# A change to a kernel

A Trainium2 kernel in raw Bass. Each change is traced through the code before it is run; then its result is given, and at the end why.

## The inputs

From the reference program:

~~~python
D_MODEL = 1024
BATCH = 1
SEQ = 512
DEPTH = 1
CHUNK = 64
POOL_WIDTH = 512
POOL_WINDOWS = (2, 4, 8, 16)
POOL_GROUPS = len(POOL_WINDOWS)
POOL_GROUP_DIM = POOL_WIDTH // POOL_GROUPS
MLSTM_WIDTH = 1024
MLSTM_HEADS = 4
MLSTM_HEAD_DIM = MLSTM_WIDTH // MLSTM_HEADS
CONV_WIDTH = 4
N_BRANCHES = 2
SPLITS = (POOL_WIDTH,
          POOL_WIDTH + MLSTM_WIDTH,
          POOL_WIDTH + 2 * MLSTM_WIDTH,
          POOL_WIDTH + 3 * MLSTM_WIDTH,
          POOL_WIDTH + 3 * MLSTM_WIDTH + 2 * MLSTM_HEADS)
IN_COLS = SPLITS[-1] + N_BRANCHES * D_MODEL
N_EXPERTS = 32
TOP_K = 4
D_FF = D_MODEL
SWIGLU_ALPHA = 1.702
SWIGLU_LIMIT = 7.0
EXPERT_BLOCK = 128
LN_EPS = 1e-5
DEEPNORM_ALPHA = (2.0 * DEPTH) ** 0.25
DEEPNORM_BETA = (8.0 * DEPTH) ** -0.25
kernel_name = 'hybrid_pool_mlstm_moe_encoder'
~~~

The reference program's inputs, by name, type and shape:

~~~text
x: float32 [1, 512, 1024]
ln0_g: float32 [1024]
ln0_b: float32 [1024]
w_in: float32 [1, 1024, 5640]
conv_w: float32 [1, 4, 1024]
conv_b: float32 [1, 1024]
w_q: float32 [1, 4, 256, 256]
w_k: float32 [1, 4, 256, 256]
b_if: float32 [1, 8]
mh_gain: float32 [1, 1024]
w_pool: float32 [1, 4, 128, 128]
b_pool: float32 [1, 512]
ls_pool: float32 [1, 512]
w_branch_pool: float32 [1, 512, 1024]
w_branch_mlstm: float32 [1, 1024, 1024]
w_out: float32 [1, 1024, 1024]
ln1_g: float32 [1, 1024]
ln1_b: float32 [1, 1024]
w_router: float32 [1, 1024, 32]
b_router: float32 [1, 32]
w_e1: float32 [1, 32, 1024, 2048]
b_e1: float32 [1, 32, 2048]
w_e2: float32 [1, 32, 1024, 1024]
b_e2: float32 [1, 32, 1024]
ln2_g: float32 [1, 1024]
ln2_b: float32 [1, 1024]
~~~

## The kernel

This version passes the check below. Parts that the changes do not touch are left out, as marked.

~~~python
from contextlib import ExitStack
import concourse.bass as bass
from concourse import mybir
F32 = mybir.dt.float32
U32 = mybir.dt.uint32
I32 = mybir.dt.int32
ALU = mybir.AluOpType
ACT = mybir.ActivationFunctionType
X_AXIS = mybir.AxisListType.X
P = 128
BANK = 512
def build_program(nc, A, out):
    _, S, D = A["x"].shape
    NT = S // P
    KD = D // P
    _, TAPS, MW = A["conv_w"].shape
    _, H, DH, _ = A["w_q"].shape
    _, PG, PGD, _ = A["w_pool"].shape
    PW = PG * PGD
    _, _, E = A["w_router"].shape
    FF = A["w_e2"].shape[2]
    KF = FF // P
    MC = MW // P
    CHANNEL_ROWS = (TAPS + 2) * MC + 2 * PG
    EC = DH // P
    TOPK = 4
    LN_EPS = 1e-5
    DEEP_ALPHA = 2.0 ** 0.25
    GLU_ALPHA = 1.702
    GLU_LIMIT = 7.0
    COL_P, COL_U, COL_V, COL_O = 0, PW, PW + MW, PW + 2 * MW
    COL_IF = PW + 3 * MW
    COL_G = COL_IF + 2 * H
    PANEL = 2 * P
    RING = 4
    WINDOWS = [2 ** (g + 1) for g in range(PG)]
    PAD = WINDOWS[-1]
    CPAD = TAPS - 1
    UST = S + CPAD + 1
    PST = S + PAD
    VW = DH + 1
    W_COLS = NT * S - P * NT * (NT - 1) // 2
    CAP = P
    ROUNDS = S // CAP
    N_ITER = ROUNDS * E
    NO_TOKEN = 1 << 20
    CG = 4
    TB = P // CG
    NB = CAP // TB
    HW_ = 2 * FF // CG
    YW = D // CG
    assert DH == PANEL and HW_ == BANK and NT == 4 and KD == 8
    w_in = A["w_in"][0]
    w_in_k = w_in.rearrange("(k p) n -> p k n", p=P)
    x_rows = A["x"][0]
    out_rows = out[0]
    x1_dram = nc.dram_tensor("x1_rows", (S, D), F32, kind="Internal").ap()
    y_dram = nc.dram_tensor("expert_rows", (S, TOPK, D), F32, kind="Internal").ap()
    y_quarters = y_dram.rearrange("t k (g n) -> (t k g) n", g=CG)
    with ExitStack() as ctx:
        def sb(name, cols, dt=F32, parts=P):
            return ctx.enter_context(nc.sbuf_tensor(name, [parts, cols], dt))
        def sem(name):
            return ctx.enter_context(nc.semaphore(name))
        X0 = sb("X0", NT * D)
        gain = sb("ln_gain", D)
        bias = sb("ln_bias", D)
        W1_COLS, W2_COLS = KD * 2 * FF, KF * D
        XT_AT = D
        B1_AT = XT_AT + KD * CAP
        B2_AT = B1_AT + 2 * FF
        HID_AT = B2_AT + D
        HID_COLS = NB * HW_ // 2
        Y_AT = HID_AT + 5 * HID_COLS
        REST_COLS = max(Y_AT + NB * YW, RING * KD * PANEL + MC * S)
        big = sb("big", W1_COLS + W2_COLS + P)
        rest = sb("rest", REST_COLS)
        gate_area = sb("gate_area", KD * S)
        P1 = sb("P1", NT * S)
        hn = sb("hn", NT * DH)
        ident = sb("ident", P)
        tri = sb("tri", P)
        tri_strict = sb("tri_strict", P)
        ones = sb("ones", BANK)
        head_sel = sb("head_sel", H * P)
        chan_rows = sb("chan_rows", P)
        chan = sb("chan", 64)
        gate_b = sb("gate_b", 2)
        m_line = sb("m_line", S)
        cols = sb("gate_cols", NT * 2 * H)
        wif = sb("w_if", KD * 2 * H)
        inv_cnt = sb("inv_cnt", PAD)
        stat = sb("stat", 96)
        wr = sb("w_router_sb", KD * E)
        br = sb("b_router_sb", E)
        top = sb("top", NT * 8)
        topi = sb("topi", NT * 8, U32)
        topf = sb("topf", NT * TOPK)
        gatew = sb("gatew", NT * TOPK)
        gsum = sb("gsum", 2 * NT)
# ... lines 101 to 110 left out
        blocks = m_line[:, 0:ROUNDS * E].bitcast(I32)
        def cut(t, at, *shape):
            n = 1
            for s in shape:
                n *= s
            v = t[:, at:at + n]
            if len(shape) == 2:
                return v.rearrange("p (a b) -> p a b", a=shape[0])
            if len(shape) == 3:
                return v.rearrange("p (a b c) -> p a b c", a=shape[0], b=shape[1])
            return v
        U_AT = KD * S
        V_AT = U_AT + MC * UST
        MIX_AT = V_AT + NT * H * VW
        P_AT = MIX_AT + PG * S
        Q_AT = P_AT + PG * PST
        K_AT = Q_AT + EC * S
        QK_AT = Q_AT + PG * S
        TMP_AT = QK_AT + 2 * H * EC * DH
        SIG_O_AT = TMP_AT + W_COLS
        assert SIG_O_AT + S <= W1_COLS + W2_COLS + P and P_AT + KD * D <= TMP_AT
        UC_AT = RING * KD * PANEL
        MERGE_ROWS = 2 * KD + PG + MC
        X0v = cut(X0, 0, NT, D)
        h0T = cut(big, 0, KD, S)
        uT = cut(big, U_AT, MC, UST)
        hnT = uT
        v_sb = cut(big, V_AT, NT, H, VW)
# ... lines 139 to 141 left out
        pool_w = cut(big, Q_AT, PG, S)
        qT = cut(big, Q_AT, EC, S)
        kT = cut(big, K_AT, EC, S)
        wqk = cut(big, QK_AT, 2 * H, EC, DH)
        wtmp = cut(big, TMP_AT, W_COLS)
        wout = cut(big, P_AT, KD, D)
        sig = cut(big, TMP_AT, 2, 2 * BANK)
        sig_o = [gate_area[:, MERGE_ROWS * P:MERGE_ROWS * P + S], big[:, SIG_O_AT:SIG_O_AT + S]]
        ring = cut(rest, 0, RING, KD, PANEL)
        ucT = cut(rest, UC_AT, MC, S)
        mergedT = ucT
        merge_w = [cut(gate_area, 0, MERGE_ROWS, P), cut(rest, 0, MERGE_ROWS, P)]
        x1T = [cut(rest, HID_AT + KD * P * b, KD, P) for b in range(2)]
        Pm = [P0, cut(P1, 0, NT, S)]
        hnv = cut(hn, 0, NT, DH)
        m_row = m_line[0:H, :]
        tile_stats = cut(stat, 0, NT, 16)
        var_all, rstd_all, newton_all = (tile_stats[:, :, c:c + 1] for c in (13, 14, 15))
        SLOTS_AT = N_ITER + 2
        FLOAT_AT = SLOTS_AT + NB * N_ITER
        SPREAD_AT = FLOAT_AT + N_ITER
        IOTA_AT = SPREAD_AT + NB * P
# ... lines 164 to 172 left out
        F_AT = 32
# ... lines 174 to 191 left out
        aT = cut(rest, HID_AT + 4 * HID_COLS, NB, 2, P)
        yS = cut(rest, Y_AT, NB, YW)
        gate_diag = place_oh
        yg = big[:, 0:NT * TOPK * D].rearrange("p (i k n) -> p i k n", i=NT, k=TOPK)
        ps = ctx.enter_context(nc.psum_tensor("ps", [P, 8, BANK], F32))
        x_landed = [sem(f"x_landed{i}") for i in range(NT)]
        ln_landed = sem("ln_landed")
        small_landed = sem("small_landed")
        wif_landed = sem("wif_landed")
        wpool_landed = sem("wpool_landed")
        wqk_landed = sem("wqk_landed")
        wout_landed = sem("wout_landed")
        router_landed = sem("router_landed")
        ring_landed = [sem(f"ring_landed{i}") for i in range(RING)]
        merge_landed = [sem(f"merge_landed{i}") for i in range(2)]
        pool_step = sem("pool_step")
        pool_mark = sem("pool_mark")
        consts_made = sem("consts_made")
        pads_made = sem("pads_made")
        dve_step = sem("dve_step")
        act_step = sem("act_step")
        h0_ready = sem("h0_ready")
        var_ready = sem("var_ready")
        rstd_ready = sem("rstd_ready")
        h0_tr = sem("h0_tr")
        h0T_ready = sem("h0T_ready")
        chan_tr = sem("chan_tr")
        chan_ready = sem("chan_ready")
        if_done = sem("if_done")
# ... lines 221 to 225 left out
        gemm_done = sem("gemm_done")
# ... lines 227 to 300 left out
        PANELS = ([("v", COL_V + PANEL * n, n) for n in range(H)]
# ... lines 302 to 304 left out
        V_ORDER = [NT * (h0 + h) + i for h0 in range(0, H, 2) for i in range(NT) for h in range(2)]
# ... lines 306 to 312 left out
        at = {what: n for n, what in enumerate(order)}
        PANEL_LAST = ([("v", NT * n + NT - 1) for n in range(H)] + [("p", 2 * n + 1) for n in range(PW // PANEL)]
                      + [("u", 2 * n + 1) for n in range(MW // PANEL)] + [("o", 2 * n + 1) for n in range(MW // PANEL)])
        S_AT = [(2, 0), (3, 0), (4, 0), (4, 256)]
        NORM0, NORM_H = 0, NT
        NORM1 = NORM_H + H
        NORM2 = NORM1 + NT
        W_AT = [S * j - P * j * (j - 1) // 2 for j in range(NT)]
        block = ctx.enter_context(nc.Block())
        @block.sync
        def _(sp):
            for i in range(NT):
                sp.dma_start(X0v[:, i, :], x_rows[P * i:P * (i + 1), :]).then_inc(x_landed[i], 16)
                if i == 0:
                    sp.dma_start(gain[:], A["ln0_g"].rearrange("(a d) -> a d", a=1).broadcast_to([P, D])).then_inc(ln_landed, 16)
                    sp.dma_start(bias[:], A["ln0_b"].rearrange("(a d) -> a d", a=1).broadcast_to([P, D])).then_inc(ln_landed, 16)
            for n, (_, c0, _) in enumerate(PANELS):
                if n >= RING:
                    sp.wait_ge(gemm_done, at[PANEL_LAST[n - RING]] + 1)
                sp.dma_start(ring[:, n % RING], w_in_k[:, :, c0:c0 + PANEL]).then_inc(ring_landed[n % RING], 16)
                if n == 1:
                    sp.dma_start(chan_rows[0:TAPS * MC, :], A["conv_w"][0].rearrange("t (c p) -> (t c) p", p=P)).then_inc(small_landed, 16)
                    r0 = TAPS * MC
                    for name, n in (("conv_b", MC), ("mh_gain", MC), ("b_pool", PG), ("ls_pool", PG)):
                        sp.dma_start(chan_rows[r0:r0 + n, :], A[name][0].rearrange("(c p) -> c p", p=P)).then_inc(small_landed, 16)
                        r0 += n
                    for j in range(2):
                        sp.dma_start(gate_b[F_AT * j:F_AT * j + H, j:j + 1], A["b_if"][0, H * j:H * (j + 1)].rearrange("(h a) -> h a", a=1)).then_inc(small_landed, 16)
                    sp.dma_start(wrv, A["w_router"][0].rearrange("(k p) e -> p k e", p=P)).then_inc(router_landed, 16)
                    sp.dma_start(br[:], A["b_router"][0:1, :].broadcast_to([P, E])).then_inc(router_landed, 16)
                    sp.dma_start(cut(wif, 0, KD, 2 * H), w_in_k[:, :, COL_IF:COL_IF + 2 * H]).then_inc(wif_landed, 16)
                if n == 3:
                    sp.wait_ge(h0_ready, NT)
                    sp.dma_start(gain[:], A["ln1_g"].broadcast_to([P, D])).then_inc(ln1_landed, 16)
                    sp.dma_start(bias[:], A["ln1_b"].broadcast_to([P, D])).then_inc(ln1_landed, 16)
                if n == 5:
                    sp.dma_start(cut(wpool, 0, PG, PGD), A["w_pool"][0].rearrange("g c d -> c g d")).then_inc(wpool_landed, 16)
                if n == 7:
                    for h in range(H):
                        for j, name in enumerate(("w_q", "w_k")):
                            sp.dma_start(wqk[:, 2 * h + j], A[name][0, h].rearrange("(c p) e -> p c e", p=P)).then_inc(wqk_landed, 16)
            w_bp = A["w_branch_pool"][0].rearrange("(k p) n -> p k n", p=P)
            w_bm = A["w_branch_mlstm"][0].rearrange("(k p) n -> p k n", p=P)
            for m in range(KD):
# ... lines 357 to 359 left out
                if m == 1:
                    sp.wait_ge(gemm_done, at[("o", MC - 1)] + 1)
                if m >= 2:
                    sp.wait_ge(y_done, m - 1)
# ... lines 364 to 370 left out
                if m == 1:
                    sp.wait_ge(gemm_done, len(order))
                    sp.dma_start(wout, A["w_out"][0].rearrange("(k p) n -> p k n", p=P)).then_inc(wout_landed, 16)
            sp.wait_ge(merged_ready, KD)
            def load_w1(it, e, first=False):
                for k in range(KD):
                    if not first:
                        sp.wait_ge(w1_used, KD * it - KD + k + 1)
                    elif k == KD - 1:
                        sp.wait_ge(wo_done, 2 * NT)
                    sp.dma_start(W1[:, k, :], A["w_e1"][0, e, P * k:P * (k + 1), :]).then_inc(w1_landed[k], 16)
            def load_w2(it, e, first=False):
                for k in range(KF // 2):
                    if not first:
                        sp.wait_ge(w2_used, (KF // 2) * it - KF // 2 + k + 1)
                    sp.dma_start(W2[:, k], A["w_e2"][0, e, 2 * P * k:2 * P * (k + 1), :].rearrange("(a p) n -> p a n", p=P)).then_inc(w2_landed[k], 16)
# ... lines 387 to 395 left out
            for i in range(NT):
                sp.wait_ge(out_ready, i + 1)
                sp.dma_start(out_rows[P * i:P * (i + 1), :], X0v[:, i, :]).then_inc(out_stored, 16)
            sp.wait_ge(out_stored, 16 * NT)
        @block.gpsimd
        def _(pool):
            n_step = [0]
            def step(ins):
                n_step[0] += 1
                ins.then_inc(pool_step, 1)
                pool.wait_ge(pool_step, n_step[0])
# ... lines 407 to 411 left out
            nc.gpsimd.memset(pT[:, :, 0:PAD], 0.0).then_inc(pads_made, 1)
            nc.gpsimd.memset(v_sb[:, :, :, DH:VW], 1.0).then_inc(pads_made, 1)
            step(nc.gpsimd.memset(tri[:], 1.0))
            step(nc.gpsimd.memset(tri_strict[:], 1.0))
# ... lines 416 to 430 left out
            for g in range(PG):
# ... lines 432 to 444 left out
                step(nc.gpsimd.tensor_scalar(pool_w[:, g, w:S], pool_w[:, g, w:S], 1.0 / w, None, ALU.mult))
                nc.gpsimd.tensor_tensor(pool_w[:, g, :], pool_w[:, g, :], pT[:, g, PAD:PST], ALU.subtract).then_inc(pooled_ready, 1)
            pool.wait_ge(pv_done, H * NT)
            step(nc.gpsimd.iota(iota_row, pattern=[[1, P]], base=0, channel_multiplier=0, allow_small_or_imprecise_dtypes=True))
# ... lines 449 to 453 left out
            pool.wait_ge(wo_done, 2 * NT)
            nc.gpsimd.memset(rest[:, B1_AT:HID_AT], 0.0).then_inc(bias_zeroed, 1)
            step(nc.gpsimd.memset(xg, 0.0))
            pool.wait_ge(x1_stored, 16 * NT)
            pool.wait_ge(tables_ready, 1)
            def own_wait():
                pool.sem_inc(pool_mark, 1)
            def gather(it, first=False):
                if not first:
                    pool.wait_ge(x_tr, it)
                    own_wait()
                nc.gpsimd.tensor_copy(idx[:], idx_table[:, bass.ds(it, 1)]).then_inc(idx_ready, 1)
                pool.wait_ge(idx_ready, it + 1)
                own_wait()
                pool.indirect_dma_start(out=xg, out_offset=None, in_=x1_dram,
                                        in_offset=bass.IndirectOffsetOnAxis(ap=idx[:, 0:1], axis=0),
                                        bounds_check=S - 1, oob_is_err=False).then_inc(xg_landed, 16)
            def scatter(it):
                pool.wait_ge(y_ready, it + 1)
                own_wait()
                nc.gpsimd.tensor_copy(slot[:], slot_table[:, bass.ds(it * NB - NB, NB)]).then_inc(slot_ready, 1)
                pool.wait_ge(slot_ready, it)
                own_wait()
                for b in range(NB):
                    pool.indirect_dma_start(out=y_quarters, out_offset=bass.IndirectOffsetOnAxis(ap=slot[:, b:b + 1], axis=0),
                                            in_=yS[:, b, :], in_offset=None,
                                            bounds_check=S * TOPK * CG - 1, oob_is_err=False).then_inc(y_stored, 16)
# ... lines 481 to 491 left out
            for i in range(NT):
                pool.wait_ge(yg_landed[i], 16)
                row = yg[:, i, TOPK - 1, :]
                step(nc.gpsimd.tensor_scalar(row, row, gatew[:, TOPK * i + TOPK - 1:TOPK * (i + 1)], None, ALU.mult))
                nc.gpsimd.tensor_tensor(X0v[:, i, :], X0v[:, i, :], row, ALU.add).then_inc(fourth_added, 1)
        @block.scalar
        def _(act):
            n_step = [0]
            def step(ins):
                n_step[0] += 1
                ins.then_inc(act_step, 1)
                act.wait_ge(act_step, n_step[0])
            def rstd(n):
                s0 = 16 * (n % 4)
                act.wait_ge(var_ready, n + 1)
                step(act.activation(stat[:, s0 + 14:s0 + 15], stat[:, s0 + 13:s0 + 14], ACT.Ln))
                act.activation(stat[:, s0 + 14:s0 + 15], stat[:, s0 + 14:s0 + 15], ACT.Exp, scale=-0.5).then_inc(rstd_ready, 1)
            def take(what, dst, func=ACT.Copy, scale=1.0):
                n = at[what]
                act.wait_ge(gemm_done, n + 1)
                act.activation(dst, ps[:, n % 2, 0:dst_cols(dst)], func, scale=scale).then_inc(gemm_out, 1)
            def dst_cols(dst):
                return dst.shape[-1]
            def take_h0T(i):
                act.wait_ge(h0_tr, i + 1)
                b = 4 + 2 * (i % 2)
                act.activation(h0T[:, :, P * i:P * (i + 1)], ps[:, b:b + 2, :].rearrange("p b (c t) -> p (b c) t", t=P), ACT.Copy).then_inc(h0T_ready, 1)
            def take_v(n):
                take(("v", V_ORDER[n]), v_sb[:, V_ORDER[n] % NT, V_ORDER[n] // NT, 0:DH])
            rstd(NORM0)
            take_h0T(0)
            rstd(NORM0 + 1)
            act.wait_ge(pads_made, 3)
            for i in range(NT):
                take_v(2 * i)
                if i + 1 < NT:
                    if i + 2 < NT:
                        rstd(NORM0 + i + 2)
                    take_h0T(i + 1)
                else:
                    act.wait_ge(chan_tr, 1)
                    act.activation(chan[:, 0:CHANNEL_ROWS], ps[:, 3, 0:CHANNEL_ROWS], ACT.Copy).then_inc(chan_ready, 1)
                take_v(2 * i + 1)
            for n in range(2 * NT, H * NT):
                take_v(n)
            act.wait_ge(if_done, 2)
            act.wait_ge(small_landed, 16 * 7)
            step(act.activation(t0_row, ps[F_AT:F_AT + H, 3, :], ACT.Abs, bias=gate_b[F_AT:F_AT + H, 1:2]))
            step(act.activation(t0_row, t0_row, ACT.Exp, scale=-1.0))
            act.activation(t0_row, t0_row, ACT.Ln, bias=1.0).then_inc(log_ready, 1)
            for g in range(PG):
                take(("p", g), pT[:, g, PAD:PST])
            act.wait_ge(tot_ready, 1)
            act.activation(em_row, em_row, ACT.Exp, scale=-1.0).then_inc(em_ready, 1)
            def silu(c):
                act.wait_ge(conv_ready, c + 1)
                act.activation(ucT[:, c, :], ucT[:, c, :], ACT.Silu).then_inc(silu_ready, 1)
# ... lines 549 to 553 left out
            def head_qk(h):
                for e in range(EC):
                    take(("qk", 2 * EC * h + e), qT[:, e, :], scale=float(DH) ** -0.5)
                for e in range(EC):
                    take(("qk", 2 * EC * h + EC + e), kT[:, e, :])
            def head_exp(h):
                for j in range(NT):
                    act.wait_ge(arg_ready, NT * h + j + 1)
                    w = wtmp[:, W_AT[j]:W_AT[j] + S - P * j]
                    act.activation(w, w, ACT.Exp, scale=-1.0).then_inc(w_ready, 1)
            def take_tr(h):
                for c in range(EC):
                    take(("tr", EC * h + c), hnT[:, EC * h + c, 0:S])
# ... lines 567 to 570 left out
            for h in range(H):
# ... lines 572 to 581 left out
                step(act.activation(rstd_all, var_all, ACT.Ln))
                act.activation(rstd_all, rstd_all, ACT.Exp, scale=-0.5).then_inc(rstd_ready, 1)
            take_tr(H - 1)
            for m in range(KD):
# ... lines 586 to 606 left out
            def take_xT(it1):
                act.wait_ge(x_tr, it1)
                act.activation(xT.rearrange("p c b t -> p c t b"), ps[:, 6:8, :].rearrange("p a (c t b) -> p (a c) t b", t=TB, b=NB), ACT.Copy).then_inc(xT_ready, 1)
            def take_actT(it):
                act.wait_ge(act_tr, it)
                act.activation(rest[:, HID_AT + 4 * HID_COLS:Y_AT], ps[:, 6:8, :].rearrange("p b t -> p (b t)"), ACT.Copy).then_inc(actT_ready, 1)
            def glu_sigmoid(it1):
                act.wait_ge(glu_ready, it1)
                act.activation(sS, gS, ACT.Sigmoid, scale=GLU_ALPHA).then_inc(sig_ready, 1)
            def load_b1(e):
                act.dma_start(b1_raw[0:P:TB, :],
                              A["b_e1"][0, bass.ds(e, 1), :].rearrange("a (g n) -> (a g) n", g=CG)).then_inc(b1_landed, 16)
            def load_b2(e):
                act.dma_start(b2_raw[0:P:TB, :],
                              A["b_e2"][0, bass.ds(e, 1), :].rearrange("a (g n) -> (a g) n", g=CG)).then_inc(b2_landed, 16)
# ... lines 622 to 629 left out
            act.wait_ge(x1_stored, 16 * NT)
            act.activation(X0[:], X0[:], ACT.Copy, scale=DEEP_ALPHA).then_inc(x1_scaled, 1)
            with act.Fori(1, n_it) as it:
                take_actT(it)
# ... lines 634 to 648 left out
        def _(dve):
            n_step = [0]
            def step(ins):
                n_step[0] += 1
                ins.then_inc(dve_step, 1)
                dve.wait_ge(dve_step, n_step[0])
            n_norm = [0]
            def piece_statistics(n, a, src):
                s0 = 16 * (n % 4)
                step(nc.vector.bn_stats(stat[:, s0 + 6 * a:s0 + 6 * a + 6], src))
            def close_statistics(n, pieces):
                s0 = 16 * (n % 4)
                step(nc.vector.bn_aggr(stat[:, s0 + 12:s0 + 14], stat[:, s0:s0 + 6 * pieces]))
                nc.vector.tensor_scalar(stat[:, s0 + 13:s0 + 14], stat[:, s0 + 13:s0 + 14], LN_EPS, None, ALU.add).then_inc(var_ready, 1)
            def statistics(n, src, width):
                pieces = max(1, width // BANK)
                w = width // pieces
                for a in range(pieces):
                    piece_statistics(n, a, src[:, w * a:w * (a + 1)])
                close_statistics(n, pieces)
            def newton(n):
                s0 = 16 * (n % 4)
                var, y, q = stat[:, s0 + 13:s0 + 14], stat[:, s0 + 14:s0 + 15], stat[:, s0 + 15:s0 + 16]
                dve.wait_ge(rstd_ready, n + 1)
                step(nc.vector.scalar_tensor_tensor(out=q, in0=y, scalar=var, in1=y, op0=ALU.mult, op1=ALU.mult))
                step(nc.vector.tensor_scalar(q, q, -0.5, 1.5, ALU.mult, ALU.add))
                step(nc.vector.tensor_tensor(y, y, q, ALU.mult))
                return y
            def layer_norm_center(n, t):
                s0 = 16 * (n % 4)
                step(nc.vector.scalar_tensor_tensor(out=t, in0=t, scalar=stat[:, s0 + 12:s0 + 13], in1=gain[:], op0=ALU.subtract, op1=ALU.mult))
            def layer_norm_scale(n, t, done):
                y = newton(n)
                nc.vector.scalar_tensor_tensor(out=t, in0=t, scalar=y, in1=bias[:], op0=ALU.mult, op1=ALU.add).then_inc(done, 1)
            for i in range(NT):
                dve.wait_ge(x_landed[i], 16)
                t = X0v[:, i, :]
                statistics(NORM0 + i, t, D)
                if i == 0:
                    dve.wait_ge(ln_landed, 32)
                layer_norm_center(NORM0 + i, t)
                layer_norm_scale(NORM0 + i, t, h0_ready)
            dve.wait_ge(if_done, 2)
            dve.wait_ge(small_landed, 16 * 7)
            dve.wait_ge(log_ready, 1)
            step(nc.vector.tensor_scalar(t1_row, ps[F_AT:F_AT + H, 3, :], gate_b[F_AT:F_AT + H, 1:2], 0.0, ALU.add, ALU.min))
            step(nc.vector.tensor_tensor(t1_row, t1_row, t0_row, ALU.subtract))
            dve.wait_ge(consts_made, 2)
            step(nc.vector.tensor_tensor_scan(f_row, ones[F_AT:F_AT + H, 0:S], t1_row, 0.0, ALU.mult, ALU.add))
            step(nc.vector.scalar_tensor_tensor(out=a_row, in0=ps[0:H, 2, :], scalar=gate_b[0:H, 0:1], in1=f_row, op0=ALU.add, op1=ALU.subtract))
            step(nc.vector.tensor_tensor_scan(m_row, ones[0:H, 0:S], a_row, 0.0, ALU.mult, ALU.max))
            nc.vector.tensor_tensor(em_row, f_row, m_row, ALU.add).then_inc(tot_ready, 1)
            dve.wait_ge(chan_ready, 1)
            r_b, r_g, r_bp, r_ls = TAPS * MC, (TAPS + 1) * MC, (TAPS + 2) * MC, (TAPS + 2) * MC + PG
            for c in range(MC):
                dve.wait_ge(gemm_out, at[("u", c)] + 1)
                for j in range(TAPS):
                    src = uT[:, c, j:j + S]
# ... lines 707 to 722 left out
            def head_args(h):
                dve.wait_ge(mb_done, h + 1)
                for j in range(NT):
                    if h >= 1:
                        dve.wait_ge(p_ready, NT * (h - 1) + j + 1)
                    nc.vector.tensor_scalar(wtmp[:, W_AT[j]:W_AT[j] + S - P * j], ps[:, 5, P * j:S], colv[:, j, h:h + 1], 0.0,
                                            ALU.subtract, ALU.max).then_inc(arg_ready, 1)
            def head_p(h):
                if h >= 2:
                    dve.wait_ge(pv_done, NT * (h - 1))
                dve.wait_ge(sc_done, h + 1)
                for j in range(NT):
                    dve.wait_ge(w_ready, NT * h + j + 1)
                    w = wtmp[:, W_AT[j]:W_AT[j] + S - P * j]
                    step(nc.vector.tensor_tensor(w[:, 0:P], w[:, 0:P], tri[:], ALU.mult))
                    b, c0 = S_AT[j]
                    nc.vector.tensor_tensor(Pm[h % 2][:, j, P * j:S], ps[:, b, c0:c0 + S - P * j], w, ALU.mult).then_inc(p_ready, 1)
            def head_norm(h):
                for i in range(NT):
# ... lines 742 to 747 left out
                    if h >= 1 and i == 0:
                        dve.wait_ge(gemm_done, at[("tr", EC * h - 1)] + 1)
                    nc.vector.tensor_scalar(hnv[:, i, :], acc_ps[:, 0:DH], stat[:, 65:66], None, ALU.mult).then_inc(num_read, 1)
                    dve.wait_ge(num_read, n + 1)
                    step(nc.vector.bn_stats(tile_stats[:, i, 0:6], hnv[:, i, :]))
# ... lines 753 to 762 left out
            def head_out(h):
                for c in range(EC):
                    m = EC * h + c
                    dve.wait_ge(gemm_out, at[("tr", m)] + 1)
                    dve.wait_ge(gemm_out, at[("o", m)] + 1)
                    nc.vector.scalar_tensor_tensor(out=hnT[:, m, 0:S], in0=hnT[:, m, 0:S], scalar=chan[:, r_g + m:r_g + m + 1],
                                                   in1=sig_o[c], op0=ALU.mult, op1=ALU.mult).then_inc(hout_ready, 1)
# ... lines 770 to 789 left out
            def top_experts(i):
                lg = logits[:, E * i:E * (i + 1)]
                dve.wait_ge(logits_done, i + 1)
                step(nc.vector.tensor_tensor(lg, ps[:, 6, E * i:E * (i + 1)], br[:], ALU.add))
                step(nc.vector.max(topv[:, i, :], lg))
                step(nc.vector.max_index(topiv[:, i, :], topv[:, i, :], lg))
                step(nc.vector.tensor_copy(tf[:, i, :], topiv[:, i, 0:TOPK]))
                step(nc.vector.tensor_tensor(oh[:, i], experts.broadcast_to([P, TOPK, E]),
                                             tf[:, i, :].rearrange("p (k a) -> p k a", a=1).broadcast_to([P, TOPK, E]), ALU.is_equal))
                nc.vector.tensor_reduce(mask[:, E * i:E * (i + 1)].rearrange("p (e a) -> p e a", a=1), oh[:, i].rearrange("p k e -> p e k"),
                                        X_AXIS, ALU.add).then_inc(mask_ready, 1)
# ... lines 801 to 869 left out
            def spread_b1(it1):
                dve.wait_ge(b1_landed, 16 * it1)
                nc.vector.memset(stat[:, 68:69], 0.0)
                nc.vector.stream_shuffle(b1_all, b1_raw, same_lane).then_inc(b1_spread, 1)
            def spread_b2(it):
                dve.wait_ge(y_ready, it)
                dve.wait_ge(b2_landed, 16 * it)
                nc.vector.memset(stat[:, 69:70], 0.0)
                nc.vector.stream_shuffle(b2_all, b2_raw, same_lane).then_inc(b2_spread, 1)
# ... lines 879 to 896 left out
            def take_y(it, first=False):
                dve.wait_ge(w2_used, it * (KF // 2))
                dve.wait_ge(b2_spread, it)
                if not first:
                    dve.wait_ge(y_stored, 16 * NB * it - 16 * NB)
                nc.vector.tensor_tensor(yS, ps[:, 4:6, :].rearrange("p a (b n) -> p (a b) n", n=YW),
                                        b2_all.rearrange("p (a n) -> p a n", a=1).broadcast_to([P, NB, YW]), ALU.add).then_inc(y_ready, 1)
            nc.vector.memset(stat[:, 66:67], 0.0).then_inc(y_ready, 1)
            for n in range(TOPK * NT):
                i, k = n // TOPK, n % TOPK
                nc.vector.tensor_scalar(gate_diag[:, n, :], ident[:], gw[:, i, k:k + 1], None, ALU.mult).then_inc(diags_ready, 1)
            spread_b1(1)
            swiglu(1, first=True)
# ... lines 910 to 935 left out
        @block.tensor
        def _(pe):
            mm = nc.tensor.matmul
            pe.wait_ge(consts_made, 2)
            def bank_for(n):
                if n >= 2:
                    pe.wait_ge(gemm_out, n - 1)
                return n % 2
            def h0_transposes(i):
                pe.wait_ge(h0_ready, i + 1)
                if i >= 2:
                    pe.wait_ge(h0T_ready, i - 1)
                b = 4 + 2 * (i % 2)
                for k in range(KD):
                    last = nc.tensor.transpose(ps[:, b + k // 4, P * (k % 4):P * (k % 4 + 1)], X0v[:, i, P * k:P * (k + 1)], ident[:])
                last.then_inc(h0_tr, 1)
            def v_product(n):
                i, h = V_ORDER[n] % NT, V_ORDER[n] // NT
                pe.wait_ge(ring_landed[h], 16)
                b = bank_for(n)
                for k in range(KD):
                    last = mm(ps[:, b, 0:DH], h0T[:, k, P * i:P * (i + 1)], ring[:, h, k, :], start=(k == 0), stop=(k == KD - 1))
                last.then_inc(gemm_done, 1)
            h0_transposes(0)
            for i in range(NT):
                pe.wait_ge(h0T_ready, i + 1)
                v_product(2 * i)
                if i + 1 < NT:
                    h0_transposes(i + 1)
                else:
                    pe.wait_ge(small_landed, 16 * 7)
                    nc.tensor.transpose(ps[:, 3, 0:CHANNEL_ROWS], chan_rows[0:CHANNEL_ROWS, :], ident[0:CHANNEL_ROWS, 0:CHANNEL_ROWS]).then_inc(chan_tr, 1)
                v_product(2 * i + 1)
            for n in range(2 * NT, H * NT):
                v_product(n)
            pe.wait_ge(wif_landed, 16)
            pe.wait_ge(chan_ready, 1)
            wifv = cut(wif, 0, KD, 2 * H)
            for k in range(KD):
                for j in range(2):
                    last = mm(ps[F_AT * j:F_AT * j + H, 2 + j, :], wifv[:, k, H * j:H * (j + 1)], h0T[:, k, :], start=(k == 0), stop=(k == KD - 1))
                    if k == KD - 1:
                        last.then_inc(if_done, 1)
            n_out = H * NT
            for n in range(H, H + PW // PANEL + MW // PANEL):
                pe.wait_ge(ring_landed[n % RING], 16 * (n // RING + 1))
                slot = ring[:, n % RING]
                for c in range(2):
                    b = bank_for(n_out)
                    for k in range(KD):
                        last = mm(ps[:, b, :], slot[:, k, P * c:P * (c + 1)], h0T[:, k, :], start=(k == 0), stop=(k == KD - 1))
                    last.then_inc(gemm_done, 1)
                    n_out += 1
                if n == H + PW // PANEL + MW // PANEL - 1:
                    pe.wait_ge(tot_ready, 1)
                    pe.wait_ge(em_ready, 1)
                    for i in range(NT):
                        for j, r in enumerate((a_row, em_row)):
                            last = nc.tensor.transpose(ps[:, 2, 2 * H * i + H * j:2 * H * i + H * (j + 1)], r[:, P * i:P * (i + 1)], ident[0:H, 0:H])
                    last.then_inc(rows_tr, 1)
                    pe.wait_ge(wpool_landed, 16)
                    wpv = cut(wpool, 0, PG, PGD)
                    for g in range(PG):
                        pe.wait_ge(pooled_ready, g + 1)
                        mm(ps[:, 4 + g, :], wpv[:, g, :], pool_w[:, g, :], start=True, stop=True).then_inc(mix_done, 1)
            def head_qk(h):
                if h == 0:
# ... lines 1003 to 1005 left out
                for j in range(2):
                    for e in range(EC):
                        b = bank_for(n)
                        for c in range(EC):
                            last = mm(ps[:, b, :], wqk[:, 2 * h + j, c, P * e:P * (e + 1)], ucT[:, EC * h + c, :], start=(c == 0), stop=(c == EC - 1))
                        last.then_inc(gemm_done, 1)
                        n += 1
                if h >= 1:
                    pe.wait_ge(arg_ready, NT * h)
                else:
                    pe.wait_ge(mixT_ready, PG)
                mm(ps[:, 5, :], cut(head_sel, 0, H, P)[0:H, h, :], m_row, start=True, stop=True).then_inc(mb_done, 1)
                pe.wait_ge(gemm_out, n)
                if h >= 1:
# ... lines 1020 to 1027 left out
            def head_pv(h):
                for i in range(NT):
                    n = NT * h + i
                    pe.wait_ge(p_ready, n + 1)
                    if n >= 2:
                        pe.wait_ge(num_read, n - 1)
                    for j in range(i + 1):
                        last = mm(ps[:, 6 + n % 2, 0:VW], Pm[h % 2][:, j, P * i:P * (i + 1)], v_sb[:, j, h, :], start=(j == 0), stop=(j == i))
                    last.then_inc(pv_done, 1)
            def head_tr(h):
                pe.wait_ge(hn_ready, NT * (h + 1))
                for c in range(EC):
                    b = bank_for(at[("tr", EC * h + c)])
                    for i in range(NT):
                        last = nc.tensor.transpose(ps[:, b, P * i:P * (i + 1)], hnv[:, i, P * c:P * (c + 1)], ident[:])
                    last.then_inc(gemm_done, 1)
            def branch_gates(m):
                gb = 2 if m % 2 == 0 else 6
# ... lines 1046 to 1056 left out
            def pool_product(m):
                if m == 0:
                    pe.wait_ge(mixT_ready, PG)
                    pe.wait_ge(p_ready, H * NT)
                for k in range(PG):
                    mm(ps[:, 4 if m % 2 == 0 else 0, :], merge_w[m % 2][:, 2 * KD + k, :], mixT[:, k, :], start=(k == 0), stop=(k == PG - 1))
            def mlstm_product(m):
                if m == 0:
                    pe.wait_ge(hout_ready, MC)
                for k in range(MC):
                    last = mm(ps[:, 5 if m % 2 == 0 else 1, :], merge_w[m % 2][:, 2 * KD + PG + k, :], hnT[:, k, 0:S], start=(k == 0), stop=(k == MC - 1))
                last.then_inc(y_done, 1)
# ... lines 1069 to 1096 left out
            def w_out_product(i, n, logits_of=None):
                if i >= 2:
                    pe.wait_ge(wo_read, 2 * (i - 2) + n + 1)
                for k in range(KD):
                    if k == KD // 2 and logits_of is not None:
                        router_logits(logits_of)
                    if i == 0 and n == 0:
                        pe.wait_ge(merged_ready, k + 1)
                    last = mm(ps[:, 2 + 2 * (i % 2) + n, :], mergedT[:, k, P * i:P * (i + 1)], wout[:, k, BANK * n:BANK * (n + 1)], start=(k == 0), stop=(k == KD - 1))
                last.then_inc(wo_done, 1)
            def x1_transposes(i):
                pe.wait_ge(x1_ready, i + 1)
                if i >= 1:
                    pe.wait_ge(x1T_ready, i)
                for k in range(KD):
                    last = nc.tensor.transpose(ps[:, k // 4, P * (k % 4):P * (k % 4 + 1)], X0v[:, i, P * k:P * (k + 1)], ident[:])
                last.then_inc(x1_tr, 1)
            def router_logits(i):
                pe.wait_ge(x1T_ready, i + 1)
                if i >= 1:
                    pe.wait_ge(mask_ready, i)
                for k in range(KD):
                    last = mm(ps[:, 6, E * i:E * (i + 1)], x1T[i % 2][:, k, :], wrv[:, k, :], start=(k == 0), stop=(k == KD - 1))
                last.then_inc(logits_done, 1)
            def ranks(i):
                pe.wait_ge(mask_ready, i + 1)
                if i >= 1:
                    pe.wait_ge(rank_read, i)
                for j in range(i + 1):
                    last = mm(ps[:, 7, E * i:E * (i + 1)], tri_strict[:] if j == i else ones[:, 0:P], mk[:, j, :], start=(j == 0), stop=(j == i))
                last.then_inc(rank_done, 1)
            def slots(i):
                for n in range(TOPK * i, TOPK * (i + 1)):
                    pe.wait_ge(pos_ready, 2 * n + 2)
                    last = mm(ps[:, 2, 0:N_ITER], place_oh[:, n, :], iter_oh[:, n, :], start=(n == 0), stop=(n == TOPK * NT - 1))
                return last
# ... lines 1133 to 1157 left out
            def x_transposes(it1):
                pe.wait_ge(xg_landed, 16 * it1)
                for k in range(KD):
                    last = nc.tensor.transpose(ps[:, 6 + k // 4, P * (k % 4):P * (k % 4 + 1)], xg[:, P * k:P * (k + 1)], ident[:])
                last.then_inc(x_tr, 1)
            def fc1_block(b, k0, used=False):
                for k in range(k0, k0 + 2):
                    for g in range(CG):
                        last = mm(ps[TB * g:TB * (g + 1), b, :], xT[:, k, b, :], W1[:, k, HW_ * g:HW_ * (g + 1)],
                                  start=(k == 0), stop=(k == KD - 1))
                    if used:
                        last.then_inc(w1_used, 1)
            def fc1_rows(it1, blocks, k0):
                for k in range(k0, k0 + 2):
                    pe.wait_ge(w1_landed[k], 16 * it1)
                with pe.If(blocks > 2):
                    with pe.If(blocks > 3):
                        fc1_block(3, k0)
                    fc1_block(2, k0)
                with pe.If(blocks > 1):
                    fc1_block(1, k0)
                fc1_block(0, k0, used=True)
            def act_transposes(it):
                pe.wait_ge(act_ready, it)
                for b in range(NB):
                    for a in range(2):
                        last = nc.tensor.transpose(ps[:, 6 + b // 2, P * (2 * (b % 2) + a):P * (2 * (b % 2) + a + 1)], aS[:, b, a, :], ident[:])
                last.then_inc(act_tr, 1)
            def fc2_block(b, k0, k1, used=False, first=False):
                for k in range(k0, k1):
                    for g in range(CG):
                        last = mm(ps[TB * g:TB * (g + 1), 4 + b // 2, YW * (b % 2):YW * (b % 2 + 1)],
                                  aT[:, b, k % 2, TB * (k // 2):TB * (k // 2 + 1)], W2[:, k // 2, k % 2, YW * g:YW * (g + 1)],
                                  start=(first and k == 0), stop=(k == KF - 1), skip_group_check=True)
                    if used and k % 2 == 1:
                        last.then_inc(w2_used, 1)
# ... lines 1194 to 1214 left out
            def blocks_of(n):
                return pe.value_load(blocks[0:1, bass.ds(n, 1)], min_val=1, max_val=NB)
# ... lines 1217 to 1254 left out
NAMES = ["x", "ln0_g", "ln0_b", "w_in", "conv_w", "conv_b", "w_q", "w_k", "b_if", "mh_gain", "w_pool", "b_pool", "ls_pool",
         "w_branch_pool", "w_branch_mlstm", "w_out", "ln1_g", "ln1_b", "w_router", "b_router", "w_e1", "b_e1", "w_e2", "b_e2",
         "ln2_g", "ln2_b"]
def kernel(**inputs):
# ... lines 1259 to 1263 left out
    for name in NAMES:
        a = np.ascontiguousarray(inputs[name])
        arrays[f"in_{name}"] = a
        aps[name] = nc.dram_tensor(f"in_{name}", a.shape, mybir.dt.from_np(a.dtype), kind="ExternalInput").ap()
    shape = inputs["x"].shape
    out = nc.dram_tensor("out_rows", shape, F32, kind="ExternalOutput").ap()
# ... lines 1270 to 1273 left out
~~~

## The check

Each version is built for the chip and then run in the instruction-level simulator with its race detector on. The run must end, and the outputs must be finite and agree with the reference within bounds. A version can fail by a data race, a semaphore race, a deadlock, NaN or inf, wrong values, a read of memory that it has not written, or a refusal by the build. The simulator fills memory that was never written with NaN and refuses most reads of bytes that still belong to an earlier tile.

## Change 1, to the kernel above

~~~diff
--- before.py
+++ after.py
@@ -84,11 +84,11 @@
         ones = sb("ones", BANK)
         head_sel = sb("head_sel", H * P)
         chan_rows = sb("chan_rows", P)
-        chan = sb("chan", 64)
+        chan = sb("chan", 64 + 2 * KD)
         gate_b = sb("gate_b", 2)
         m_line = sb("m_line", S)
         cols = sb("gate_cols", NT * 2 * H)
-        wif = sb("w_if", KD * 2 * H)
+        if_rows = sb("if_rows", NT * 2 * H)
         inv_cnt = sb("inv_cnt", PAD)
         stat = sb("stat", 96)
         wr = sb("w_router_sb", KD * E)
@@ -148,6 +148,10 @@
         sig = cut(big, TMP_AT, 2, 2 * BANK)
         sig_o = [gate_area[:, MERGE_ROWS * P:MERGE_ROWS * P + S], big[:, SIG_O_AT:SIG_O_AT + S]]
         ring = cut(rest, 0, RING, KD, PANEL)
+        last_v = cut(rest, (H - 1) * KD * PANEL, KD, PANEL + 2 * H)
+        GAIN_ROW = 64
+        gain_col, bias_col = (chan[:, GAIN_ROW + KD * n:GAIN_ROW + KD * (n + 1)] for n in range(2))
+        if_tok = cut(if_rows, 0, NT, 2 * H)
         ucT = cut(rest, UC_AT, MC, S)
         mergedT = ucT
         merge_w = [cut(gate_area, 0, MERGE_ROWS, P), cut(rest, 0, MERGE_ROWS, P)]
@@ -198,6 +202,11 @@
         ln_landed = sem("ln_landed")
         small_landed = sem("small_landed")
         wif_landed = sem("wif_landed")
+        ln0_rows_landed = sem("ln0_rows_landed")
+        ln0_tr = sem("ln0_tr")
+        ln0_cols_ready = sem("ln0_cols_ready")
+        xhat_ready = sem("xhat_ready")
+        if_out = sem("if_out")
         wpool_landed = sem("wpool_landed")
         wqk_landed = sem("wqk_landed")
         wout_landed = sem("wout_landed")
@@ -321,16 +330,25 @@
         block = ctx.enter_context(nc.Block())
         @block.sync
         def _(sp):
-            for i in range(NT):
+            def load_x(i):
                 sp.dma_start(X0v[:, i, :], x_rows[P * i:P * (i + 1), :]).then_inc(x_landed[i], 16)
-                if i == 0:
-                    sp.dma_start(gain[:], A["ln0_g"].rearrange("(a d) -> a d", a=1).broadcast_to([P, D])).then_inc(ln_landed, 16)
-                    sp.dma_start(bias[:], A["ln0_b"].rearrange("(a d) -> a d", a=1).broadcast_to([P, D])).then_inc(ln_landed, 16)
+            load_x(0)
+            for j, name in enumerate(("ln0_g", "ln0_b")):
+                sp.dma_start(chan_rows[GAIN_ROW + KD * j:GAIN_ROW + KD * (j + 1), :], A[name].rearrange("(c p) -> c p", p=P)).then_inc(ln0_rows_landed, 16)
             for n, (_, c0, _) in enumerate(PANELS):
                 if n >= RING:
                     sp.wait_ge(gemm_done, at[PANEL_LAST[n - RING]] + 1)
-                sp.dma_start(ring[:, n % RING], w_in_k[:, :, c0:c0 + PANEL]).then_inc(ring_landed[n % RING], 16)
-                if n == 1:
+                if n == H - 1:
+                    sp.dma_start(last_v[:, :, 0:PANEL], w_in_k[:, :, c0:c0 + PANEL]).then_inc(ring_landed[n], 16)
+                    sp.dma_start(last_v[:, :, PANEL:PANEL + 2 * H], w_in_k[:, :, COL_IF:COL_IF + 2 * H]).then_inc(wif_landed, 16)
+                else:
+                    sp.dma_start(ring[:, n % RING], w_in_k[:, :, c0:c0 + PANEL]).then_inc(ring_landed[n % RING], 16)
+                if n < NT - 1:
+                    load_x(n + 1)
+                if n == H - 1:
+                    sp.dma_start(gain[:], A["ln0_g"].rearrange("(a d) -> a d", a=1).broadcast_to([P, D])).then_inc(ln_landed, 16)
+                    sp.dma_start(bias[:], A["ln0_b"].rearrange("(a d) -> a d", a=1).broadcast_to([P, D])).then_inc(ln_landed, 16)
+                if n == H - 1:
                     sp.dma_start(chan_rows[0:TAPS * MC, :], A["conv_w"][0].rearrange("t (c p) -> (t c) p", p=P)).then_inc(small_landed, 16)
                     r0 = TAPS * MC
                     for name, n in (("conv_b", MC), ("mh_gain", MC), ("b_pool", PG), ("ls_pool", PG)):
@@ -340,8 +358,7 @@
                         sp.dma_start(gate_b[F_AT * j:F_AT * j + H, j:j + 1], A["b_if"][0, H * j:H * (j + 1)].rearrange("(h a) -> h a", a=1)).then_inc(small_landed, 16)
                     sp.dma_start(wrv, A["w_router"][0].rearrange("(k p) e -> p k e", p=P)).then_inc(router_landed, 16)
                     sp.dma_start(br[:], A["b_router"][0:1, :].broadcast_to([P, E])).then_inc(router_landed, 16)
-                    sp.dma_start(cut(wif, 0, KD, 2 * H), w_in_k[:, :, COL_IF:COL_IF + 2 * H]).then_inc(wif_landed, 16)
-                if n == 3:
+                if n == 5:
                     sp.wait_ge(h0_ready, NT)
                     sp.dma_start(gain[:], A["ln1_g"].broadcast_to([P, D])).then_inc(ln1_landed, 16)
                     sp.dma_start(bias[:], A["ln1_b"].broadcast_to([P, D])).then_inc(ln1_landed, 16)
@@ -513,11 +530,22 @@
             def dst_cols(dst):
                 return dst.shape[-1]
             def take_h0T(i):
-                act.wait_ge(h0_tr, i + 1)
-                b = 4 + 2 * (i % 2)
-                act.activation(h0T[:, :, P * i:P * (i + 1)], ps[:, b:b + 2, :].rearrange("p b (c t) -> p (b c) t", t=P), ACT.Copy).then_inc(h0T_ready, 1)
+                if i == 0:
+                    act.wait_ge(ln0_cols_ready, 1)
+                for k in range(KD):
+                    act.wait_ge(h0_tr, 2 * i + k // 4 + 1)
+                    b = 4 + 2 * (i % 2) + k // 4
+                    act.activation(h0T[:, k, P * i:P * (i + 1)], ps[:, b, P * (k % 4):P * (k % 4 + 1)], ACT.Identity,
+                                   scale=gain_col[:, k:k + 1], bias=bias_col[:, k:k + 1]).then_inc(h0T_ready, 1)
             def take_v(n):
-                take(("v", V_ORDER[n]), v_sb[:, V_ORDER[n] % NT, V_ORDER[n] // NT, 0:DH])
+                i, h = V_ORDER[n] % NT, V_ORDER[n] // NT
+                if h == H - 1:
+                    act.wait_ge(gemm_done, at[("v", V_ORDER[n])] + 1)
+                    act.activation(if_tok[:, i, :], ps[:, n % 2, DH:DH + 2 * H], ACT.Copy).then_inc(if_out, 1)
+                take(("v", V_ORDER[n]), v_sb[:, i, h, 0:DH])
+            act.preload_act_table_set("natural_log_exp_and_others")
+            act.wait_ge(ln0_tr, 1)
+            act.activation(chan[:, GAIN_ROW:GAIN_ROW + 2 * KD], ps[:, 3, 0:2 * KD], ACT.Copy).then_inc(ln0_cols_ready, 1)
             rstd(NORM0)
             take_h0T(0)
             rstd(NORM0 + 1)
@@ -684,10 +712,15 @@
                 dve.wait_ge(x_landed[i], 16)
                 t = X0v[:, i, :]
                 statistics(NORM0 + i, t, D)
-                if i == 0:
-                    dve.wait_ge(ln_landed, 32)
-                layer_norm_center(NORM0 + i, t)
-                layer_norm_scale(NORM0 + i, t, h0_ready)
+                y = newton(NORM0 + i)
+                nc.vector.tensor_scalar(t, t, stat[:, 16 * i + 12:16 * i + 13], y, ALU.subtract, ALU.mult).then_inc(xhat_ready, 1)
+            dve.wait_ge(ln_landed, 32)
+            for i in range(NT):
+                t = X0v[:, i, :]
+                dve.wait_ge(xhat_ready, i + 1)
+                dve.wait_ge(h0_tr, 2 * (i + 1))
+                step(nc.vector.tensor_tensor(t, t, gain[:], ALU.mult))
+                nc.vector.tensor_tensor(t, t, bias[:], ALU.add).then_inc(h0_ready, 1)
             dve.wait_ge(if_done, 2)
             dve.wait_ge(small_landed, 16 * 7)
             dve.wait_ge(log_ready, 1)
@@ -942,40 +975,52 @@
                     pe.wait_ge(gemm_out, n - 1)
                 return n % 2
             def h0_transposes(i):
-                pe.wait_ge(h0_ready, i + 1)
-                if i >= 2:
-                    pe.wait_ge(h0T_ready, i - 1)
+                pe.wait_ge(xhat_ready, i + 1)
                 b = 4 + 2 * (i % 2)
                 for k in range(KD):
+                    if i >= 2 and k % 4 == 0:
+                        pe.wait_ge(h0T_ready, KD * (i - 2) + k + 4)
                     last = nc.tensor.transpose(ps[:, b + k // 4, P * (k % 4):P * (k % 4 + 1)], X0v[:, i, P * k:P * (k + 1)], ident[:])
-                last.then_inc(h0_tr, 1)
+                    if k % 4 == 3:
+                        last.then_inc(h0_tr, 1)
             def v_product(n):
                 i, h = V_ORDER[n] % NT, V_ORDER[n] // NT
                 pe.wait_ge(ring_landed[h], 16)
                 b = bank_for(n)
+                w = DH
+                if h == H - 1:
+                    pe.wait_ge(wif_landed, 16)
+                    w = DH + 2 * H
                 for k in range(KD):
-                    last = mm(ps[:, b, 0:DH], h0T[:, k, P * i:P * (i + 1)], ring[:, h, k, :], start=(k == 0), stop=(k == KD - 1))
+                    if n == 0:
+                        pe.wait_ge(h0T_ready, k + 1)
+                    rhs = last_v[:, k, :] if h == H - 1 else ring[:, h, k, :]
+                    last = mm(ps[:, b, 0:w], h0T[:, k, P * i:P * (i + 1)], rhs, start=(k == 0), stop=(k == KD - 1))
                 last.then_inc(gemm_done, 1)
+            def gate_rows():
+                pe.wait_ge(chan_ready, 1)
+                for j in range(2):
+                    for i in range(NT):
+                        pe.wait_ge(if_out, i + 1)
+                        last = mm(ps[F_AT * j:F_AT * j + H, 2 + j, P * i:P * (i + 1)], if_tok[:, i, H * j:H * (j + 1)], ident[:], start=True, stop=True)
+                    last.then_inc(if_done, 1)
+            pe.wait_ge(ln0_rows_landed, 32)
+            nc.tensor.transpose(ps[:, 3, 0:2 * KD], chan_rows[GAIN_ROW:GAIN_ROW + 2 * KD, :],
+                                ident[GAIN_ROW:GAIN_ROW + 2 * KD, GAIN_ROW:GAIN_ROW + 2 * KD]).then_inc(ln0_tr, 1)
             h0_transposes(0)
             for i in range(NT):
-                pe.wait_ge(h0T_ready, i + 1)
+                if i >= 1:
+                    pe.wait_ge(h0T_ready, KD * (i + 1))
                 v_product(2 * i)
                 if i + 1 < NT:
                     h0_transposes(i + 1)
                 else:
                     pe.wait_ge(small_landed, 16 * 7)
+                    pe.wait_ge(ln0_cols_ready, 1)
                     nc.tensor.transpose(ps[:, 3, 0:CHANNEL_ROWS], chan_rows[0:CHANNEL_ROWS, :], ident[0:CHANNEL_ROWS, 0:CHANNEL_ROWS]).then_inc(chan_tr, 1)
                 v_product(2 * i + 1)
             for n in range(2 * NT, H * NT):
                 v_product(n)
-            pe.wait_ge(wif_landed, 16)
-            pe.wait_ge(chan_ready, 1)
-            wifv = cut(wif, 0, KD, 2 * H)
-            for k in range(KD):
-                for j in range(2):
-                    last = mm(ps[F_AT * j:F_AT * j + H, 2 + j, :], wifv[:, k, H * j:H * (j + 1)], h0T[:, k, :], start=(k == 0), stop=(k == KD - 1))
-                    if k == KD - 1:
-                        last.then_inc(if_done, 1)
             n_out = H * NT
             for n in range(H, H + PW // PANEL + MW // PANEL):
                 pe.wait_ge(ring_landed[n % RING], 16 * (n // RING + 1))
@@ -986,6 +1031,8 @@
                         last = mm(ps[:, b, :], slot[:, k, P * c:P * (c + 1)], h0T[:, k, :], start=(k == 0), stop=(k == KD - 1))
                     last.then_inc(gemm_done, 1)
                     n_out += 1
+                if n == H:
+                    gate_rows()
                 if n == H + PW // PANEL + MW // PANEL - 1:
                     pe.wait_ge(tot_ready, 1)
                     pe.wait_ge(em_ready, 1)
~~~

### Trace

1. The diff in order.
- SBUF: `chan` goes 64 to 80 columns; `wif` (64) is replaced by `if_rows` (32).
- Views: `last_v` in `rest`, `gain_col`/`bias_col` in `chan`, `if_tok`.
- Semaphores: five new ones.
- SP: x loads are interleaved with panels. LN0 gain and bias also arrive as rows 64..79 of `chan_rows`. Panel 3 goes into `last_v` with the gate columns. Small loads move to n == 3, LN1 loads to n == 5.
- ACT: table preload, copy of gain columns from bank 3, per-chunk `take_h0T` with scale and bias, an extra copy in `take_v`.
- DVE: x-hat first, gain and bias later in place.
- PE: LN0 transpose into bank 3, half-tile `h0_tr` increments, 264-wide v product, `gate_rows` after panel 4.

2. `last_v` extent. It starts at 3*8*256 = 6144 and spans 8*264 = 2112, ending at 8256. `UC_AT` is 4*8*256 = 8192, so it covers the first 64 columns of `ucT[:, 0]`. Can the convolution destroy weights still in use? DVE touches channel c only after `gemm_out` reaches `at[("u", c)] + 1`. PE issues u products after all v and p products, and ACT signals only after `gemm_done`; matmuls complete in program order. The tail is dead by then. Panel 7 rewrites slot 3 after `gemm_done` covers `("v", 15)`, the last v product. Other tenants of that range, if any in left-out lines, cannot be checked.

3. SP loop variable. The small block does `for name, n in (...)`, leaving n = PG = 4. It now runs at n == 3, after the panel choice, `load_x` and gain tests. The following tests are 5 and 7, so 4 triggers neither, and enumerate resets n. `load_x` runs for tiles 1, 2, 3 at n = 0, 1, 2. `small_landed` gets 1 + 4 + 2 = 7 transfers, matching `16 * 7`.

4. LN0 columns. Rows 64..71 and 72..79 receive `ln0_g` and `ln0_b` as [8, 128]; `CHANNEL_ROWS` = 6*8 + 8 = 56, disjoint. PE waits `ln0_rows_landed` 32, both transfers. Operands start at partition 64 on both sides, a legal row-tile start, with identity block [64:80, 64:80]. Output is [128, 16] in bank 3. ACT waits `ln0_tr`, writes `chan[:, 64:80]`, and waits `ln0_cols_ready` before using it as a scalar. PE waits the same semaphore before the later chan transpose into bank 3, closing the overwrite. Column k, partition p holds gain[128k + p], which is what h0T chunk k needs.

5. `preload_act_table_set` names a set that the Trainium skill lists as holding exp and ln; cheap functions appear in every set. The builder method itself is not shown. Identity with [P, 1] scale and bias is an ordinary ACTIVATE form.

6. `take_h0T` against `h0_transposes`. Tile 0: PE writes bank 4, increments to 1, bank 5, to 2. ACT waits 1 for k = 0..3, 2 for k = 4..7. Tile 1: banks 6 and 7, counts 3 and 4. Tile 2, k = 0: PE waits `h0T_ready` 4, the four reads of bank 4; k = 4 waits 8. Tile 3 waits 12 and 16, tile 1's reads of banks 6 and 7. No bank is read while written. Product 0 waits k + 1 per chunk; i = 1, 2, 3 wait 16, 24, 32.

7. DVE x-hat. Mean sits at column 12 (stepped `bn_aggr`), y comes from stepped `newton`; `tensor_scalar` gives (t - mean) * y and signals `xhat_ready`. The second loop waits `xhat_ready` i + 1 and `h0_tr` 2(i + 1), so PE has read all eight chunks before tile i is overwritten. `ln_landed` 32 covers gain and bias. Product is stepped before the add.

8. Does removing PE's `h0_ready` wait strand a later reader of X0? SP waits `h0_ready` 4 at n == 5 before overwriting gain and bias, then issues later panels and `wout`; PE waits those, and the w_out readers follow PE. The order is carried through SP.

9. Startup cycle check. ACT runs rstd(0), take_h0T(0), rstd(1), take_v(0), rstd(2), take_h0T(1), take_v(1), take_v(2), rstd(3). PE v(0) needs tile 0 only; DVE tile 2 needs rstd(2), after v(0); PE reaches transposes(2) after v(2), which needs tile 1 only. Tile 3 needs rstd(3), after take_v(2), available. SP up to n == 3 waits for nothing, so x, gain and small data always arrive. At n == 5 the wait needs `h0_tr` 8, reached by PE with the first panels. No cycle.

10. Wide v product. h = 3 falls at n = 9, 11, 13, 15, bank 1, columns 0..263, inside 512. PE waits both `ring_landed[3]` and `wif_landed`. ACT waits `gemm_done`, copies 256..263 to `if_tok`, then the take increments `gemm_out`. Could PE reuse bank 1 before the first copy finished? The Trainium skill gives ScalarE a strict FIFO; the signalling read of the same bank follows the copy on that queue. The skill does not word completion order for ACT as it does for matmuls, a small residue.

11. `gate_rows`. After panel 4, products 16 and 17 need `gemm_out` 15 and 16, all v takes, which ACT does before waiting `if_done`. Then `chan_ready` and `if_out` 1..4 are met. Output [4, 128] at partitions 0 or 32, banks 2 and 3, equals if_tok transposed; each group starts and stops alone, so clearing bits loses no sum. `if_done` rises twice, matching both waits for 2. ACT then computes the logs and drains p products; PE's product 18 waits `gemm_out` 17 without blocking that chain.

12. Removed `wif`: all printed uses are replaced, and SBUF shrinks by 16 columns net. Numerically gain and bias are applied to identical x-hat values.

13. Weighing. No printed line gives a failure. The riskiest new access is `last_v`'s 64 columns over `ucT`, closed by `dve.wait_ge(gemm_out, at[("u", c)] + 1)`. Residual doubt lies in unseen aliases and the preload call. The forecast is a pass.

Verdict before the run: it passes the check (chance of passing: 84 in 100).

### Result

The version passed the check. It also gave the right result on a Trainium2 chip.

## Why change 1 passed

A near version failed with a data race:

~~~text
PsumBankConflict: PSUM bank conflict (core 0): Activation READ(ps) and the earlier PE WRITE(ps) both use PSUM bank 4, partitions 0-31, and nothing orders them: the earlier instruction is PE instruction #5 and engine Activation is only synchronized with PE instructions through #2.
Prior Instruction I-2171 :  PE Matmult out=[dt.float32@ps_set+2432:[[4096, 128], [1, 128]]] in=[dt.float32@ident_set:[[128, 128], [1, 128]], dt.float32@X0_set+384:[[4096, 128], [1, 128]]] start_tensor_calc=True stop_tensor_calc=True is_transpose=True tile_size=(128, 128) tile_position=(0, 0)  update:S[h0_tr]++1
[cut]
~~~

From that version to this one:

~~~diff
--- before.py
+++ after.py
@@ -534,5 +534,5 @@
                     act.wait_ge(ln0_cols_ready, 1)
                 for k in range(KD):
-                    act.wait_ge(h0_tr, KD * i + k + 1)
+                    act.wait_ge(h0_tr, 2 * i + k // 4 + 1)
                     b = 4 + 2 * (i % 2) + k // 4
                     act.activation(h0T[:, k, P * i:P * (i + 1)], ps[:, b, P * (k % 4):P * (k % 4 + 1)], ACT.Identity,
@@ -719,5 +719,5 @@
                 t = X0v[:, i, :]
                 dve.wait_ge(xhat_ready, i + 1)
-                dve.wait_ge(h0_tr, KD * (i + 1))
+                dve.wait_ge(h0_tr, 2 * (i + 1))
                 step(nc.vector.tensor_tensor(t, t, gain[:], ALU.mult))
                 nc.vector.tensor_tensor(t, t, bias[:], ALU.add).then_inc(h0_ready, 1)
@@ -979,7 +979,9 @@
                 b = 4 + 2 * (i % 2)
                 for k in range(KD):
-                    if i >= 2:
-                        pe.wait_ge(h0T_ready, KD * (i - 2) + k + 1)
-                    nc.tensor.transpose(ps[:, b + k // 4, P * (k % 4):P * (k % 4 + 1)], X0v[:, i, P * k:P * (k + 1)], ident[:]).then_inc(h0_tr, 1)
+                    if i >= 2 and k % 4 == 0:
+                        pe.wait_ge(h0T_ready, KD * (i - 2) + k + 4)
+                    last = nc.tensor.transpose(ps[:, b + k // 4, P * (k % 4):P * (k % 4 + 1)], X0v[:, i, P * k:P * (k + 1)], ident[:])
+                    if k % 4 == 3:
+                        last.then_inc(h0_tr, 1)
             def v_product(n):
                 i, h = V_ORDER[n] % NT, V_ORDER[n] // NT
~~~

The easiest place to break is the handoff of banks 4 to 7 between PE transposes and ACT's chunked `take_h0T`. Each bank holds four 128-column chunks.

The near version signalled `h0_tr` after every transpose, and ACT waited `KD * i + k + 1`. ACT could therefore read chunk 0 of bank 4 while PE wrote chunk 3. The message fits: `ps_set+2432` is 4*512 + 384, bank 4 chunk 3, and its input is `X0_set+384`. Activation was synchronized only through PE #2, likely the k = 0 transpose, while the write was #5. The rule, in the message and in the Trainium skill's PSUM page, guards bank and quadrant, not address.

Here `if k % 4 == 3:` guards the increment, and ACT waits `2 * i + k // 4 + 1`, so all four writes of a bank precede its first read. For reuse, `pe.wait_ge(h0T_ready, KD * (i - 2) + k + 4)` gives 4, 8, 12, 16, so all four reads precede the next write. The near version's `k + 1` there, taken alone, would have let PE write after one read, but PE's waits for `h0T_ready` 16 and 24 before products 2 and 4 already cover those reads; that half is not run separately. DVE's `2 * (i + 1)` follows the new count.

The trace in hindsight. The forecast was right. Step 6 decided it: `h0_tr` 1 and 2 for tile 0, 3 and 4 for tile 1, then `h0T_ready` 4, 8, 12, 16, all recounted, with whole-bank ordering both ways. Step 13 instead ranked the 64 columns of `last_v` over `ucT` as the riskiest access; that overlap is real and ordered, but the near run points to the bank handoff. Steps 2 and 13 left aliases in unprinted lines open, step 5 the preload call, step 10 the ScalarE order; the clean run settles them for the checker, and the chip run gave right values.

To carry over. When a copy out of PSUM is split into chunks that share a bank with the producer's next writes, check that each semaphore count covers the whole bank in both directions, write before read and read before rewrite.
